# Prompt attention scores: zero-padded key tile replaced by a duplicated 64-row key tile, with the heads laid out anew over the score banks

A Trainium2 kernel in raw Bass, reviewed for correctness before it was run.

## The reference

~~~python
import math
import jax, jax.numpy as jnp
from jax import lax
import numpy as np
D_MODEL = 1024
BATCH = 1
SEQ = 512
DEPTH = 1
DEC_BATCH = 8
DEC_SEQ = 1
PAST_LEN = 1024
PAGE_SIZE = 128
LRU_WIDTH = D_MODEL // 2
LRU_BLOCKS = 8
LRU_BLOCK = LRU_WIDTH // LRU_BLOCKS
CONV_WIDTH = 4
LRU_C = 8.0
N_HEADS = 8
N_KV_HEADS = 2
HEAD_DIM = 64
Q_PER_KV = N_HEADS // N_KV_HEADS
ATTN_WIDTH = N_HEADS * HEAD_DIM
KV_WIDTH = N_KV_HEADS * HEAD_DIM
WINDOW = 128
BLOCK = 128
MIX_WIDTH = LRU_WIDTH + ATTN_WIDTH
IN_WIDTH = 2 * LRU_WIDTH + ATTN_WIDTH + 2 * KV_WIDTH
SPLITS = (LRU_WIDTH, 2 * LRU_WIDTH, 2 * LRU_WIDTH + ATTN_WIDTH, 2 * LRU_WIDTH + ATTN_WIDTH + KV_WIDTH)
N_GROUPS = 4
EXPERTS_PER_GROUP = 8
N_EXPERTS = N_GROUPS * EXPERTS_PER_GROUP
TOP_K = 2
D_EXPERT = D_MODEL // 4
DEEPNORM_ALPHA = (2.0 * DEPTH) ** 0.25
DEEPNORM_BETA = (8.0 * DEPTH) ** -0.25
LN_EPS = 1e-5
RMS_EPS = 1e-6
kernel_name = 'hymba_rglru_swa_sink_hier_moe_deepnorm_step'
def layer_norm(x, g, b):
    xf = x.astype(jnp.float32)
    mu = jnp.mean(xf, -1, keepdims=True)
    var = jnp.mean(jnp.square(xf - mu), -1, keepdims=True)
    return ((xf - mu) * lax.rsqrt(var + LN_EPS) * g + b).astype(x.dtype)
def rms_norm(x, g):
    xf = x.astype(jnp.float32)
    return (xf * lax.rsqrt(jnp.mean(xf * xf, -1, keepdims=True) + RMS_EPS) * g).astype(x.dtype)
def ada_modulation(c, w_ada, b_ada):
    m = jax.nn.silu(c) @ w_ada + b_ada
    return [t[:, None, :] for t in jnp.split(m, 6, axis=-1)]
def causal_conv(u, ctx, w, b):
    T = u.shape[1]
    up = jnp.concatenate([ctx.astype(u.dtype), u], axis=1)
    out = b + sum(w[k] * up[:, k:k + T] for k in range(CONV_WIDTH))
    return out, up[:, -(CONV_WIDTH - 1):]
def block_diag(x, w, b):
    xb = x.reshape(x.shape[:-1] + (LRU_BLOCKS, LRU_BLOCK))
    return (jnp.einsum('btnd,nde->btne', xb, w) + b).reshape(x.shape)
def rg_lru(x, h0, w_a, b_a, w_x, b_x, lam):
    xf = x.astype(jnp.float32)
    r = jax.nn.sigmoid(block_diag(xf, w_a, b_a))
    i = jax.nn.sigmoid(block_diag(xf, w_x, b_x))
    log_a = -LRU_C * r * jax.nn.softplus(-lam.astype(jnp.float32))
    a = jnp.exp(log_a)
    bterm = jnp.sqrt(-jnp.expm1(2.0 * log_a)) * (i * xf)
    def combine(e1, e2):
        a1, b1 = e1
        a2, b2 = e2
        return a1 * a2, a2 * b1 + b2
    A, Bc = lax.associative_scan(combine, (a, bterm), axis=1)
    h = A * h0.astype(jnp.float32)[:, None, :] + Bc
    return h, h[:, -1]
def sink_softmax(s, mask, sinks):
    s = jnp.where(mask, s, -jnp.inf)
    sk = sinks.astype(jnp.float32).reshape(N_KV_HEADS, Q_PER_KV)[:, :, None, None]
    sk = jnp.broadcast_to(sk, s.shape[:-1] + (1,))
    p = jax.nn.softmax(jnp.concatenate([s, sk], axis=-1), axis=-1)
    return p[..., :-1]
def window_attention_prompt(q, k, v, sinks):
    Bn, T = q.shape[:2]
    nb = T // BLOCK
    qb = q.reshape(Bn, nb, BLOCK, N_KV_HEADS, Q_PER_KV, HEAD_DIM)
    def band(z):
        zb = z.reshape(Bn, nb, BLOCK, N_KV_HEADS, HEAD_DIM)
        prev = jnp.pad(zb, ((0, 0), (1, 0), (0, 0), (0, 0), (0, 0)))[:, :-1]
        return jnp.concatenate([prev, zb], axis=2)
    kb, vb = band(k), band(v)
    s = jnp.einsum('bnqkgd,bnskd->bnkgqs', qb, kb).astype(jnp.float32) * (HEAD_DIM ** -0.5)
    qi = jnp.arange(BLOCK)[:, None]
    sj = jnp.arange(2 * BLOCK)[None, :]
    rel = BLOCK + qi - sj
    local = (rel >= 0) & (rel <= WINDOW)
    no_prev = (jnp.arange(nb)[:, None, None] == 0) & (sj[None] < BLOCK)
    mask = (local[None] & ~no_prev)[None, :, None, None]
    p = sink_softmax(s, mask, sinks)
    o = jnp.einsum('bnkgqs,bnskd->bnqkgd', p.astype(vb.dtype), vb)
    return o.reshape(Bn, T, ATTN_WIDTH)
def window_attention_sample(q, k, v, k_buf, v_buf, sinks):
    Bn, S = q.shape[:2]
    kk = jnp.concatenate([k_buf.astype(k.dtype), k], axis=1)
    vv = jnp.concatenate([v_buf.astype(v.dtype), v], axis=1)
    qg = q.reshape(Bn, S, N_KV_HEADS, Q_PER_KV, HEAD_DIM)
    s = jnp.einsum('bqkgd,bskd->bkgqs', qg, kk).astype(jnp.float32) * (HEAD_DIM ** -0.5)
    j = jnp.arange(S)[:, None]
    m = jnp.arange(WINDOW + S)[None, :]
    mask = (m >= j) & (m <= WINDOW + j)
    p = sink_softmax(s, mask, sinks)
    o = jnp.einsum('bkgqs,bskd->bqkgd', p.astype(vv.dtype), vv)
    return o.reshape(Bn, S, ATTN_WIDTH), kk[:, -WINDOW:], vv[:, -WINDOW:]
def hier_moe(h, w_group, b_group, w_router, b_router, w_gate, w_up, w_down):
    hf = h.astype(jnp.float32)
    pg = jax.nn.softmax(hf @ w_group + b_group, axis=-1)
    g_val, g_idx = lax.top_k(pg, 1)
    logits_all = jnp.einsum('btd,gde->btge', hf, w_router) + b_router
    onehot_g = jax.nn.one_hot(g_idx[..., 0], N_GROUPS, dtype=jnp.float32)
    pe = jax.nn.softmax(jnp.einsum('btge,btg->bte', logits_all, onehot_g), axis=-1)
    e_val, e_idx = lax.top_k(pe, TOP_K)
    weight = g_val * e_val / jnp.sum(e_val, -1, keepdims=True)
    expert = g_idx * EXPERTS_PER_GROUP + e_idx
    combine = jnp.sum(jax.nn.one_hot(expert, N_EXPERTS, dtype=jnp.float32) * weight[..., None], axis=-2)
    a = jnp.einsum('btd,edf->btef', h, w_gate)
    u = jnp.einsum('btd,edf->btef', h, w_up)
    z = jax.nn.silu(a) * u * combine[..., None].astype(a.dtype)
    return jnp.einsum('btef,efd->btd', z, w_down).astype(h.dtype)
def decoder_layer(x, c, conv_ctx, h0, k_buf, v_buf, lw):
    (w_ada, b_ada, w_in, conv_w, conv_b, w_rg_a, b_rg_a, w_rg_x, b_rg_x, lru_lambda, sinks,
     g_lru, g_attn, w_out, ln1_g, ln1_b, w_group, b_group, w_router, b_router,
     w_gate, w_up, w_down, ln2_g, ln2_b) = lw
    Bn, T = x.shape[:2]
    sh1, sc1, gt1, sh2, sc2, gt2 = ada_modulation(c, w_ada, b_ada)
    h = x * (1.0 + sc1) + sh1
    zin = h @ w_in
    xb, gate, q, k, v = jnp.split(zin, SPLITS, axis=-1)
    xc, conv_state = causal_conv(xb, conv_ctx, conv_w, conv_b)
    hs, h_last = rg_lru(xc, h0, w_rg_a, b_rg_a, w_rg_x, b_rg_x, lru_lambda)
    y_lru = (hs * jax.nn.gelu(gate.astype(jnp.float32))).astype(x.dtype)
    q = q.reshape(Bn, T, N_HEADS, HEAD_DIM)
    k = k.reshape(Bn, T, N_KV_HEADS, HEAD_DIM)
    v = v.reshape(Bn, T, N_KV_HEADS, HEAD_DIM)
    if k_buf is None:
        y_att = window_attention_prompt(q, k, v, sinks)
        k_new, v_new = k[:, -WINDOW:], v[:, -WINDOW:]
    else:
        y_att, k_new, v_new = window_attention_sample(q, k, v, k_buf, v_buf, sinks)
    mix = jnp.concatenate([rms_norm(y_lru, g_lru), rms_norm(y_att, g_attn)], axis=-1) @ w_out
    x = layer_norm(DEEPNORM_ALPHA * x + (1.0 + gt1) * mix, ln1_g, ln1_b)
    h = x * (1.0 + sc2) + sh2
    f = hier_moe(h, w_group, b_group, w_router, b_router, w_gate, w_up, w_down)
    x = layer_norm(DEEPNORM_ALPHA * x + (1.0 + gt2) * f, ln2_g, ln2_b)
    return x, conv_state, h_last, k_new, v_new
def setup_inputs(seed: int = 0) -> dict:
    key = jax.random.key(seed)
    ks = jax.random.split(key, 40)
    f32 = jnp.float32
    L = DEPTH
    def nrm(k, shape, scale):
        return jax.random.normal(k, shape, f32) * scale
    w_in = nrm(ks[8], (L, D_MODEL, IN_WIDTH), D_MODEL ** -0.5)
    w_in = w_in.at[..., IN_WIDTH - KV_WIDTH:].multiply(DEEPNORM_BETA)
    a_c = jax.random.uniform(ks[15], (L, LRU_WIDTH), f32, 0.9, 0.999)
    s = a_c ** (1.0 / LRU_C)
    lru_lambda = jnp.log(s) - jnp.log1p(-s)
    return {
        'x_prompt': nrm(ks[0], (BATCH, SEQ, D_MODEL), 1.0),
        'x_sample': nrm(ks[1], (DEC_BATCH, DEC_SEQ, D_MODEL), 1.0),
        'c_prompt': nrm(ks[2], (BATCH, D_MODEL), 1.0),
        'c_sample': nrm(ks[3], (DEC_BATCH, D_MODEL), 1.0),
        'state_conv': nrm(ks[4], (L, DEC_BATCH, CONV_WIDTH - 1, LRU_WIDTH), 1.0),
        'state_h': nrm(ks[5], (L, DEC_BATCH, LRU_WIDTH), 0.5),
        'cache_k': nrm(ks[6], (L, DEC_BATCH, WINDOW, N_KV_HEADS, HEAD_DIM), 1.0),
        'cache_v': nrm(ks[7], (L, DEC_BATCH, WINDOW, N_KV_HEADS, HEAD_DIM), DEEPNORM_BETA),
        'w_ada': nrm(ks[9], (L, D_MODEL, 6 * D_MODEL), 0.1 * D_MODEL ** -0.5),
        'b_ada': nrm(ks[10], (L, 6 * D_MODEL), 0.01),
        'w_in': w_in,
        'conv_w': nrm(ks[11], (L, CONV_WIDTH, LRU_WIDTH), CONV_WIDTH ** -0.5),
        'conv_b': nrm(ks[12], (L, LRU_WIDTH), 0.01),
        'w_rg_a': nrm(ks[13], (L, LRU_BLOCKS, LRU_BLOCK, LRU_BLOCK), LRU_BLOCK ** -0.5),
        'b_rg_a': nrm(ks[14], (L, LRU_BLOCKS, LRU_BLOCK), 0.01),
        'w_rg_x': nrm(ks[16], (L, LRU_BLOCKS, LRU_BLOCK, LRU_BLOCK), LRU_BLOCK ** -0.5),
        'b_rg_x': nrm(ks[17], (L, LRU_BLOCKS, LRU_BLOCK), 0.01),
        'lru_lambda': lru_lambda,
        'sinks': nrm(ks[18], (L, N_HEADS), 1.0),
        'g_lru': 1.0 + nrm(ks[19], (L, LRU_WIDTH), 0.01),
        'g_attn': 1.0 + nrm(ks[20], (L, ATTN_WIDTH), 0.01),
        'w_out': nrm(ks[21], (L, MIX_WIDTH, D_MODEL), DEEPNORM_BETA * MIX_WIDTH ** -0.5),
        'ln1_g': 1.0 + nrm(ks[22], (L, D_MODEL), 0.01),
        'ln1_b': nrm(ks[23], (L, D_MODEL), 0.01),
        'w_group': nrm(ks[24], (L, D_MODEL, N_GROUPS), D_MODEL ** -0.5),
        'b_group': nrm(ks[25], (L, N_GROUPS), 0.01),
        'w_router': nrm(ks[26], (L, N_GROUPS, D_MODEL, EXPERTS_PER_GROUP), D_MODEL ** -0.5),
        'b_router': nrm(ks[27], (L, N_GROUPS, EXPERTS_PER_GROUP), 0.01),
        'w_gate': nrm(ks[28], (L, N_EXPERTS, D_MODEL, D_EXPERT), D_MODEL ** -0.5),
        'w_up': nrm(ks[29], (L, N_EXPERTS, D_MODEL, D_EXPERT), D_MODEL ** -0.5),
        'w_down': nrm(ks[30], (L, N_EXPERTS, D_EXPERT, D_MODEL), DEEPNORM_BETA * D_EXPERT ** -0.5),
        'ln2_g': 1.0 + nrm(ks[31], (L, D_MODEL), 0.01),
        'ln2_b': nrm(ks[32], (L, D_MODEL), 0.01),
    }
def reference(x_prompt, x_sample, c_prompt, c_sample, state_conv, state_h, cache_k, cache_v,
              w_ada, b_ada, w_in, conv_w, conv_b, w_rg_a, b_rg_a, w_rg_x, b_rg_x, lru_lambda, sinks,
              g_lru, g_attn, w_out, ln1_g, ln1_b, w_group, b_group, w_router, b_router,
              w_gate, w_up, w_down, ln2_g, ln2_b):
    xp, xs = x_prompt, x_sample
    conv_p, h_p, k_p, v_p = [], [], [], []
    conv_s, h_s, k_s, v_s = [], [], [], []
    for l in range(DEPTH):
        lw = (w_ada[l], b_ada[l], w_in[l], conv_w[l], conv_b[l], w_rg_a[l], b_rg_a[l], w_rg_x[l],
              b_rg_x[l], lru_lambda[l], sinks[l], g_lru[l], g_attn[l], w_out[l], ln1_g[l], ln1_b[l],
              w_group[l], b_group[l], w_router[l], b_router[l], w_gate[l], w_up[l], w_down[l],
              ln2_g[l], ln2_b[l])
        zero_ctx = jnp.zeros((xp.shape[0], CONV_WIDTH - 1, LRU_WIDTH), xp.dtype)
        zero_h = jnp.zeros((xp.shape[0], LRU_WIDTH), jnp.float32)
        xp, cp, hp, kp, vp = decoder_layer(xp, c_prompt, zero_ctx, zero_h, None, None, lw)
        xs, cs, hs, kss, vss = decoder_layer(xs, c_sample, state_conv[l], state_h[l], cache_k[l], cache_v[l], lw)
        conv_p.append(cp); h_p.append(hp); k_p.append(kp); v_p.append(vp)
        conv_s.append(cs); h_s.append(hs); k_s.append(kss); v_s.append(vss)
    return (xp, xs,
            jnp.stack(conv_p), jnp.stack(h_p), jnp.stack(k_p), jnp.stack(v_p),
            jnp.stack(conv_s), jnp.stack(h_s), jnp.stack(k_s), jnp.stack(v_s))
_drawn_inputs = setup_inputs
def setup_inputs(seed=0):
    import zlib
    import numpy as np
    out = dict(_drawn_inputs(seed))
    spreads = {}
    factors = {'b_rg_a': 8.0,
     'b_rg_x': 8.0,
     'sinks': 6.683,
     'g_lru': 8.0,
     'g_attn': 7.782,
     'ln1_g': 3.756,
     'ln1_b': 4.549,
     'b_group': 7.217,
     'ln2_g': 33.158,
     'ln2_b': 31.742,
     'b_router': 8.0}
    for name, (base, spread) in spreads.items():
        noise = np.random.default_rng([zlib.crc32(name.encode()), seed]).standard_normal(out[name].shape)
        drawn = base * np.exp(spread * noise) if base else spread * noise
        out[name] = __import__('jax').numpy.asarray(drawn.astype(out[name].dtype))
    for name, factor in factors.items():
        out[name] = (out[name] * factor).astype(out[name].dtype)
    return out
~~~

## The kernel before

This version passed the check below.

Parts that the change does not touch are left out, as marked.

~~~python
import concourse.bass as bass
from concourse import mybir
from contextlib import ExitStack
F32 = mybir.dt.float32
BF16 = mybir.dt.bfloat16
I32 = mybir.dt.int32
U32 = mybir.dt.uint32
ALU = mybir.AluOpType
ACT = mybir.ActivationFunctionType
AX = mybir.AxisListType
P = 128
D = 1024
KD = D // P
T = 512
NS = 8
NT = T + NS
TT = T // P
HALF = 256
NC = NS + 1
W = 512
FW = W // P
INW = 1792
CW = 4
LB = 64
NH, NKV, HD = 8, 2, 64
G = NH // NKV
WIN = 128
NG, EPG, NE = 4, 8, 32
DE = 256
CAP = 64
NPAIR = NE // 2
MAXSTEP = (2 * NT + (CAP - 1) * NPAIR) // CAP
RING = 4
AHEAD = RING - 1
TURNS = (MAXSTEP + RING - 1) // RING
MINTURNS = NPAIR // RING
NSTEP = RING * TURNS + RING
ALPHA = 2.0 ** 0.25
LN_EPS = 1e-5
RMS_EPS = 1e-6
SCALE = HD ** -0.5
NEG = -1e30
NOWHERE = 1 << 20
CONV = T + CW - 1 + NS * CW
XC = CONV - (CW - 1)
S0 = T + CW - 1
XH = XC // 2
def build(nc, A, O):
    ctx = ExitStack()
    with ctx:
# ... lines 51 to 93 left out
        X = row("X", [P, RING, D], "w", 0)
        XT = row("XT", [P, 2, KD, P], "w", 16384)
# ... lines 96 to 98 left out
        yo = row("yo", [P, RING, D], "y", 0)
        kc = row("kc", [P, NS, P], "m", 0)
        kbT = row("kbT", [P, NS, WIN + 1], "m", 4096)
        vc = row("vc", [P, NS, P], "m", 8224)
        ps = row("ps", [P, 2, WIN + 1], "m", 12320)
        psT = row("psT", [P, 2, P], "m", 13376)
        qz = row("qz", [P, NS, 32], "m", 14400)
        pnd = row("pnd", [NS, 2, P], "m", 15424)
        pnm = row("pnm", [P, 2, NS], "m", 16448)
        knv = row("knv", [NS, 2, P], "m", 16512)
        klast = row("klast", [P, P], "m", 17536)
        tails = row("tails", [20, FW, P], "m", 18048)
        mod = row("mod", [P, 5, D], "m", 0)
        sq = row("sq", [P, 2 * FW, NT], "h", 0)
        smod = row("smod", [NS, 4, D], "h", 0)
        ada = row("ada", [P, 4, 2048], "r", 0)
        win = row("win", [P, 3, KD, 256], "r", 32768)
        crow = row("crow", [NC, D], "r", 57344)
        csil = row("csil", [NC, D], "r", 61440)
        fill = row("fill", [P, 2 * NSTEP], "r", 65536, I32)
        prm = row("prm", [40, P], "r", 66784)
        stt_in = row("stt_in", [32, W], "r", 67296)
        b_row = row("b_row", [P, 2, 512], "y", 4 * NT * 4)
        m_sb2 = row("m_sb2", [P, 512], "r", 32768)
        b_row2 = row("b_row2", [P, 512], "r", 34816)
        cT = row("cT", [P, KD, 32], "r", 96448)
        mT = row("mT", [P, 2, KD, NC], "r", 97472)
        qT = row("qT", [P, FW, NT], "r", 71744)
        kTz = row("kTz", [P, NKV, 2, T], "r", 57344)
        vtok = row("vtok", [P, TT, P], "r", 65536)
        kvT = row("kvT", [P, 2, NT], "r", 67584)
        PT = row("PT", [P, 2, NKV, G * P], "r", 80064)
        Pm = [row("P0", [P, NH, 2 * P], "r", 88256), row("P1", [P, NH, 2 * P], "h", 4 * NT * 4),
              row("P2", [P, NH, 2 * P], "r", 49152)]
        u = row("u", [P, 2, D], "r", 73728)
        h2 = row("h2", [P, 2, D], "r", 81920)
        h2T = row("h2T", [P, KD, NT], "r", 49152)
        wr = row("wr", [P, KD, NG + NE], "r", 94208)
        LGT = row("LGT", [NG + NE, NT], "r", 90112)
        rs = row("rs", [P, 264], "r", 96448)
        gb = row("gb", [P, D], "r", 67584)
        EXW = 2 * KD * DE + 2 * D
        GU = 2 * KD * DE
        SETS = 3
        wex = [row("wex0", [P, 2, EXW], "r", 0), row("wex1", [P, 2, EXW], "r", 8 * EXW), row("wex2", [P, 2, EXW], "x", 0)]
        yy = row("yy", [P, TT + 1, 2, D], "r", 0)
        wdiag = row("wdiag", [P, TT + 1, 2, P], "r", 65536)
        yout = row("yout", [P, 2, D], "w", 0)
        ident = small("ident", [P, P])
        mask = small("mask", [P, 2, P])
        tri = small("tri", [P, P], BF16)
        ones_bf = small("ones_bf", [P, P], BF16)
        ones = small("ones", [P, 32])
        iota_e = small("iota_e", [P, NE])
        iota_i = small("iota_i", [P, NE], I32)
        pair_id = small("pair_id", [P, TT + 1, 2, 2], I32)
        bsel = small("bsel", [P, 2, NS])
# ... lines 156 to 159 left out
        tail_in = small("tail_in", [P, FW, 20])
        sinks8 = small("sinks8", [P, 2, NH])
        sink_s = small("sink_s", [P, 2])
        mx = small("mx", [P, 2, NH])
        nb = small("nb", [P, 2, NH])
        es = small("es", [P, 2, NH])
        sums = small("sums", [P, 2, NH])
        rden = small("rden", [P, 2, NH])
        sv = small("sv", [P, 8, 2])
        rT = small("rT", [P, TT + 1, 2])
# ... lines 170 to 189 left out
        LG = row("LG", [P, TT + 1, NG + NE], "y", 11776)
# ... lines 191 to 206 left out
        B = [ctx.enter_context(nc.psum_tensor(f"B{i}", [P, 512], F32)) for i in range(8)]
        m_dram = nc.dram_tensor("m_dram", (NC, 6, D), F32).ap()
        h_dram = nc.dram_tensor("h_dram", (NT, D), F32).ap()
        x1_dram = nc.dram_tensor("x1_dram", (NT, D), F32).ap()
        y_dram = nc.dram_tensor("y_dram", (2 * NT, D), F32).ap()
        table = nc.dram_tensor("table", (2 * NSTEP * CAP, 2), I32).ap()
        def sem(name):
            return ctx.enter_context(nc.semaphore(name))
# ... lines 215 to 220 left out
        down_in = ada_in[:SETS]
        consts, kz_zero = sem("consts"), sem("kz_zero")
        csil_ready, cT_ps, cT_ready = sem("csil_ready"), sem("cT_ps"), sem("cT_ready")
        xT_ps, xT_v, xT_a, xs_ps = sem("xT_ps"), sem("xT_v"), sem("xT_a"), sem("xs_ps")
# ... lines 225 to 235 left out
        snb_ready, sexp_done, sP_ready, sPT_ps, sPT_ready, sO_ps, sO_stored = (sem(n) for n in (
            "snb_ready", "sexp_done", "sP_ready", "sPT_ps", "sPT_ready", "sO_ps", "sO_stored"))
        S_ps, S_masked, nb_ready, exp_done, rden_ready, P_ready, Pv_ready = (sem(n) for n in (
            "S_ps", "S_masked", "nb_ready", "exp_done", "rden_ready", "P_ready", "Pv_ready"))
        PT_ps, PT_ready, O_ps, O_stored = (sem(n) for n in ("PT_ps", "PT_ready", "O_ps", "O_stored"))
        sq_ready, ss_sum_ps, ms_ready, rs_ready, rT_ready = (sem(n) for n in (
# ... lines 242 to 262 left out
        ORDER = [0, 8, 1, 9, 2, 10, 3, 11, 12, 13, 4, 5, 6, 7]
        WCH = [0, 4, 1, 5, 6, 2, 3]
        GELU_AT, K_AT = 10, 8
        LAST = [max(q for q in range(len(ORDER)) if ORDER[q] // 2 == c) for c in WCH]
        HALVES = [(0, HALF), (HALF, NT - HALF)]
        TILES = [(t, P) for t in range(TT)] + [(TT, NS)]
        MIX = [(i, t, P if t < TT else NS) for i, t in enumerate([*range(TT - 1), TT, TT - 1])]
# ... lines 270 to 276 left out
        def _(sp):
# ... lines 278 to 287 left out
            for n, c in enumerate(WCH):
# ... lines 289 to 291 left out
                if n == 3:
# ... lines 293 to 299 left out
                    sp.dma_start(O[6][0, :, 0:CW - 2, :], A["state_conv"][0, :, 1:CW - 1, :]).then_inc(cache_done, 16)
            def load_expert(e, p, q, parts=(True, True)):
                got = w_in[p % SETS]
                to = wex[p % SETS]
# ... lines 304 to 313 left out
            def store_modulation(r, rows_):
                sp.wait_ge(m_ready, 2 * r)
                for g in range(4):
                    c0 = r * 2048 + g * 512
                    sp.dma_start(md[:, c0:c0 + 512], rows_[32 * g:32 * g + NC, :]).then_inc(m_stored, 16)
            store_modulation(1, m_sb[:, 1, :])
            sp.wait_ge(ylru, FW)
# ... lines 321 to 356 left out
            sp.wait_ge(x1_stored, 16 * (TT + 1))
            load_expert(4, 2, 0, (True, False))
            sp.wait_ge(X_in[AHEAD - 1], 16)
            load_expert(4, 2, 0, (False, True))
            load_expert(5, 2, 1)
            for n, a in ((3, "ln2_g"), (4, "ln2_b")):
                sp.dma_start(mod[:, n, :], A[a].broadcast_to((P, D))).then_inc(lnp_in, 16)
            sp.wait_ge(steps_ready, 1)
            def load_pair(i, j):
                last_step = sp.value_load(pend_i[0:1, bass.ds(SETS * i + (j - SETS), 1)], min_val=1, max_val=MAXSTEP)
                for half, done in enumerate((gu_ps, y_ps)):
                    sp.wait_ge(done, last_step)
                    for q in range(2):
                        load_expert(2 * SETS * i + (2 * j + q), j, q, (half == 0, half == 1))
            with sp.Fori(1, NPAIR // SETS) as i:
                for j in range(SETS):
# ... lines 373 to 393 left out
        def _(pool):
# ... lines 395 to 419 left out
            step(pool.affine_select(out=mask[:, 0, :], in_=mask[:, 0, :], compare_op=ALU.is_ge, fill=NEG, base=0,
                                    pattern=[[1, P]], channel_multiplier=-1))
            step(pool.affine_select(out=mask[:, 1, :], in_=mask[:, 1, :], compare_op=ALU.is_ge, fill=NEG, base=0,
                                    pattern=[[-1, P]], channel_multiplier=1))
            step(pool.affine_select(out=tri[:, :], in_=tri[:, :], compare_op=ALU.is_gt, fill=0.0, base=0,
                                    pattern=[[1, P]], channel_multiplier=-1))
            link(pool.affine_select(out=bsel[:, :, :], in_=bsel[:, :, :], compare_op=ALU.is_ge, fill=0.0, base=0,
                                    pattern=[[P, 2], [-32, NS]], channel_multiplier=1))
            step(pool.affine_select(out=bsel[:, :, :], in_=bsel[:, :, :], compare_op=ALU.is_ge, fill=0.0, base=31,
                                    pattern=[[-P, 2], [32, NS]], channel_multiplier=-1))
            pool.wait_ge(pool_step, steps[0])
            pool.tensor_copy(iota_e[:, :], iota_i[:, :]).then_inc(consts, 1)
            pool.dma_start(table.rearrange("(p n) w -> p (n w)", p=P), fill[:, :]).then_inc(tab_init, 16)
            for j in range(4):
                pool.dma_start(b_row[32 * j:32 * j + NC, :, :],
                               A["b_ada"].rearrange("a (r j n) -> a r j n", r=3, j=4)[:, 0:2, j, :].broadcast_to((NC, 2, 512))).then_inc(brow_in, 16)
            wa = A["w_ada"][0].rearrange("(p k) n -> p k n", k=KD)
            for j in range(KD, 3 * KD - 4):
                pool.wait_ge(ada_used, j - 3)
                if j == KD:
                    for g, a in enumerate(("w_rg_a", "w_rg_x")):
                        wv = A[a][0].rearrange("(f n) d e -> n d f e", n=2)
                        for n in range(2):
                            pool.dma_start(wrg[64 * n:64 * n + 64, g, :, 64 * n:64 * n + 64], wv[n]).then_inc(wrg_in, 16)
                pool.dma_start(ada[:, j % 4, :], wa[:, j % KD, (j // KD) * 2048:(j // KD + 1) * 2048]).then_inc(ada2_in[j % 4], 16)
                if j == 2 * KD:
                    pool.wait_ge(tab_init, 16)
                    pool.wait_ge(cT_ps, 1)
                    pool.memset(kTz[:, :, :, :], 0.0).then_inc(kz_zero, 1)
                    pool.memset(qz[:, :, :], 0.0).then_inc(kz_zero, 1)
            def late_bias_and_states():
                pool.wait_ge(win_ps, 2 * len(ORDER))
                link(pool.memset(b_row2[:, :], 0.0))
                for j in range(4):
                    pool.dma_start(b_row2[32 * j:32 * j + NC, :],
                                   A["b_ada"].rearrange("a (r j n) -> a r j n", r=3, j=4)[:, 2, j, :].broadcast_to((NC, 512))).then_inc(brow_in, 16)
                pool.wait_ge(vt_ready, 4)
                rows_ = tails[:, :, :].rearrange("r f p -> r (f p)")
                pool.dma_start(O[2][0, 0], rows_[0:3, :]).then_inc(state_done, 16)
                pool.dma_start(O[6][0, :, CW - 2, :], rows_[3:11, :]).then_inc(state_done, 16)
                pool.dma_start(O[3][0], rows_[11:12, :]).then_inc(state_done, 16)
                pool.dma_start(O[7][0], rows_[12:20, :]).then_inc(state_done, 16)
                pool.wait_ge(vt_ready, 3)
                pool.dma_start(O[4][0, 0].rearrange("w k d -> w (k d)"), klast[:, :]).then_inc(state_done, 16)
                pool.dma_start(O[5][0, 0].rearrange("w k d -> w (k d)"), vtok[:, TT - 1, :]).then_inc(state_done, 16)
                for n in range(2):
                    pool.dma_start(O[8 + n][0, :, WIN - 1].rearrange("b k d -> b (k d)"), knv[:, n, :]).then_inc(state_done, 16)
            for b in range(TT):
                keys = slice(0, 2 * P) if b else slice(P, 2 * P)
                pool.wait_ge(rden_ready, b + 1)
                for h in range(G, NH):
                    pool.tensor_scalar(Pm[b % 3][:, h, keys], Pm[b % 3][:, h, keys], rden[:, b % 2, h:h + 1], None,
                                       ALU.mult).then_inc(P_ready, 1)
                if b == 0:
                    late_bias_and_states()
            pool.wait_ge(mod_in, 16 * 5)
            for rows_, n, got in ((mod, P, None), (smod, NS, smod_in)):
# ... lines 477 to 528 left out
            for s in range(AHEAD):
                gather(s, s, s)
            turn(0, True)
            with pool.Fori(1, MINTURNS) as i:
                turn(i, False)
# ... lines 534 to 552 left out
        def _(act):
# ... lines 554 to 566 left out
            act.dma_start(stt_in[24:32, :], A["state_h"][0]).then_inc(small_in, 16)
            act.dma_start(sinks8[:, 0, :], A["sinks"].broadcast_to((P, NH))).then_inc(small_in, 16)
            act.wait_ge(consts, 1)
            for j in range(4):
                act.dma_start(sink_s[32 * j:32 * j + NH, 0:1], A["sinks"].rearrange("a h -> h a")).then_inc(small_in, 16)
            for k in range(1, KD, 2):
                act.wait_ge(xT_ps, k + 1)
# ... lines 574 to 596 left out
            def copy_cached_keys():
                for n in range(2):
                    act.wait_ge(kcT_ps, n + 1)
                    act.activation(kbT[:, 4 * n:4 * n + 4, 0:WIN], B[6 + n][:, :].rearrange("p (b w) -> p b w", w=WIN),
                                   ACT.Copy).then_inc(kcT_ready, 1)
            def sample_exponentials():
                act.wait_ge(snb_ready, 1)
                for n in range(2):
                    act.activation(sv[:, 3, n:n + 1], sink_s[:, 0:1], ACT.Exp, bias=sv[:, 2, n:n + 1]).then_inc(sexp_done, 1)
                for n in range(2):
                    act.activation(ps[:, n, :], ps[:, n, :], ACT.Exp, scale=SCALE, bias=sv[:, 2, n:n + 1],
                                   accum_out=sv[:, 4, n:n + 1]).then_inc(sexp_done, 1)
            for q, f in enumerate(ORDER):
                b0 = (q % 2) * 2
                if q < K_AT and q % 2 == 0:
                    act.wait_ge(win_ps, 2 * q + 1)
                    if f >= 2:
                        act.wait_ge(xc_ready, f - 1)
                    act.activation(xb[:, f % 2, CW - 1:CW - 1 + HALF], B[b0][:, 0:HALF], ACT.Copy).then_inc(zin_ready, 1)
                    act.wait_ge(win_ps, 2 * q + 2)
                    act.activation(xb[:, f % 2, CW - 1 + HALF:CW - 1 + T], B[b0 + 1][:, 0:T - HALF], ACT.Copy).then_inc(zin_ready, 1)
                    act.activation(xb[:, f % 2, S0 + CW - 1:CONV:CW], B[b0 + 1][:, T - HALF:NT - HALF], ACT.Copy).then_inc(zin_ready, 1)
                elif q < K_AT:
                    for h, (c0, cn) in enumerate(HALVES):
                        act.wait_ge(win_ps, 2 * q + h + 1)
                        act.activation(qT[:, f - 8, c0:c0 + cn], B[b0 + h][:, 0:cn], ACT.Copy).then_inc(q_ready, 1)
                elif q < GELU_AT:
                    if q == K_AT:
                        act.wait_ge(kz_zero, 2)
                        act.wait_ge(tab_init, 16)
                    for h, (c0, cn) in enumerate(HALVES):
                        act.wait_ge(win_ps, 2 * q + h + 1)
                        if q == K_AT:
                            cp = min(cn, T - c0)
                            for kv in range(NKV):
                                for half in range(2):
                                    act.activation(kTz[64 * half:64 * half + 64, kv, half, c0:c0 + cp],
                                                   B[b0 + h][64 * kv:64 * kv + 64, 0:cp], ACT.Copy)
                        act.activation(kvT[:, q - K_AT, c0:c0 + cn], B[b0 + h][:, 0:cn], ACT.Copy).then_inc(kv_ready, 1)
                else:
                    if q == GELU_AT:
                        act.wait_ge(lru_done, FW)
                    for h, (c0, cn) in enumerate(HALVES):
                        act.wait_ge(win_ps, 2 * q + h + 1)
                        act.activation(gel[:, q - GELU_AT, c0:c0 + cn], B[b0 + h][:, 0:cn], ACT.Gelu_apprx_tanh).then_inc(gelu_ready, 1)
                if 1 <= q <= K_AT:
                    lru_act((q - 1) // 2, (q - 1) % 2)
                if q == GELU_AT + 1:
                    copy_cached_keys()
                if q == GELU_AT + 2:
                    sample_exponentials()
            act.wait_ge(ylru, FW)
            for f in range(FW):
                act.activation(sq[:, f, :], yT[:, f, :], ACT.Square).then_inc(sq_ready, 1)
            def exps(b):
                keys = slice(0, 2 * P) if b else slice(P, 2 * P)
                act.wait_ge(nb_ready, 2 * (b + 1))
                act.activation(es[:, b % 2, :], es[:, b % 2, :], ACT.Exp).then_inc(exp_done, 1)
                for h in range(NH):
                    act.activation(Pm[b % 3][:, h, keys], Pm[b % 3][:, h, keys], ACT.Exp, scale=SCALE,
                                   bias=nb[:, b % 2, h:h + 1], accum_out=sums[:, b % 2, h:h + 1]).then_inc(exp_done, 1)
            def pt_count(b):
                return 0 if b == 0 else 2 + 4 * (b - 1)
            def evacuate_PT(b):
                first = pt_count(b)
                kbs = (0, 1) if b else (1,)
                for n, (kb, kv) in enumerate((kb, kv) for kv in range(NKV) for kb in kbs):
                    act.wait_ge(PT_ps, first + n + 1)
                    if b and n == 0:
                        act.wait_ge(O_ps, b)
                    act.activation(PT[:, kb, kv, :], B[4 + n % 2][:, :], ACT.Copy).then_inc(PT_ready, 1)
            for b in range(TT + 1):
                if b < TT:
# ... lines 670 to 721 left out
            copy_XT(0, 0)
            turn(0, True)
            with act.Fori(1, MINTURNS) as i:
                turn(i, False)
# ... lines 726 to 738 left out
        def _(dve):
# ... lines 740 to 830 left out
                o = xc[:, f % 3, :]
                dve.wait_ge(decay_ready, 2 * f + 1)
                link(dve.tensor_tensor(a2[:, :], aa[:, :], aa[:, :], ALU.mult))
                dve.wait_ge(decay_ready, 2 * f + 2)
                link(dve.scalar_tensor_tensor(out=a2[:, :], in0=a2[:, :], scalar=1.0, in1=th[:, :], op0=ALU.add, op1=ALU.mult))
                dve.tensor_scalar(a2[:, :], a2[:, :], 1e-30, None, ALU.max).then_inc(bnorm_ready, 1)
                link(dve.scalar_tensor_tensor(out=ti[:, :], in0=ti[:, :], scalar=1.0, in1=o, op0=ALU.add, op1=ALU.mult))
                dve.wait_ge(broot_ready, f + 1)
                link(dve.tensor_tensor(ti[:, :], ti[:, :], a2[:, :], ALU.mult))
                link(dve.tensor_tensor_scan(yT[:, f, 0:T], aa[:, 0:T], ti[:, 0:T], 0.0, ALU.mult, ALU.add))
                link(dve.tensor_tensor(yT[:, f, T:NT], aa[:, S0:XC:CW], stT[:, f, 24:32], ALU.mult))
                link(dve.tensor_tensor(yT[:, f, T:NT], yT[:, f, T:NT], ti[:, S0:XC:CW], ALU.add))
                dve.tensor_copy(tail_in[:, f, 11:20], yT[:, f, T - 1:NT]).then_inc(lru_done, 1)
            conv(0)
            for f in range(1, FW):
                conv(f)
                lru(f - 1)
            lru(FW - 1)
            modulation(1)
            def times_gate(f):
                dve.wait_ge(gelu_ready, 2 * (f + 1))
                dve.tensor_tensor(yT[:, f, :], yT[:, f, :], gel[:, f, :], ALU.mult).then_inc(ylru, 1)
            dve.wait_ge(vt_ps, 1)
            dve.tensor_copy(vtok[:, :, :], B[5][:, :].rearrange("p (t d) -> p t d", d=P)).then_inc(vt_ready, 1)
            dve.tensor_copy(klast[:, :], B[6][:, 0:P]).then_inc(vt_ready, 1)
            dve.tensor_copy(knv[:, :, :], B[6][0:NS, P:3 * P].rearrange("p (c d) -> p c d", d=P)).then_inc(vt_ready, 1)
            dve.wait_ge(vt_ps, 2)
            dve.tensor_copy(tails[:, :, :], B[7][0:20, :].rearrange("p (f d) -> p f d", d=P)).then_inc(vt_ready, 1)
            dve.wait_ge(kz_zero, 2)
            dve.wait_ge(q_ready, 2 * FW)
            for kv in range(NKV):
                for half in range(2):
                    dve.tensor_copy(qz[64 * kv:64 * kv + 64, :, kv * G + half:(kv + 1) * G:2].rearrange("p b i -> p i b"),
                                    qT[64 * half:64 * half + 64, 2 * kv:2 * kv + 2, T:NT]).then_inc(qz_ready, 1)
            dve.wait_ge(kv_ready, 2)
            dve.tensor_copy(kbT[:, :, WIN:WIN + 1], kvT[:, 0, T:NT].rearrange("p (b a) -> p b a", a=1)).then_inc(qz_ready, 1)
            times_gate(0)
            times_gate(1)
            dve.wait_ge(ss_ps, 1)
            sc = B[5][:, 0:2 * (WIN + 1)].rearrange("p (n w) -> p n w", w=WIN + 1)
            step(dve.tensor_copy(ps[:, :, :], sc))
            link(dve.tensor_reduce(sv[:, 0, :], sc, AX.X, ALU.max))
            link(dve.tensor_scalar(sv[:, 1, :], sv[:, 0, :], sink_s[:, 1:2], None, ALU.max))
            dve.tensor_scalar(sv[:, 2, :], sv[:, 1, :], -SCALE, None, ALU.mult).then_inc(snb_ready, 1)
            times_gate(2)
            dve.wait_ge(sexp_done, 4)
            link(dve.tensor_tensor(sv[:, 5, :], sv[:, 4, :], sv[:, 3, :], ALU.add))
            link(dve.reciprocal(sv[:, 6, :], sv[:, 5, :]))
            for n in range(2):
                link(dve.tensor_scalar(ps[:, n, :], ps[:, n, :], sv[:, 6, n:n + 1], None, ALU.mult))
                dve.tensor_scalar(pnm[:, n, :], bsel[:, n, :], ps[:, n, WIN:WIN + 1], None, ALU.mult).then_inc(sP_ready, 1)
            times_gate(3)
            def mask_rows(b):
                keys = slice(0, 2 * P) if b else slice(P, 2 * P)
                kn = 2 * P if b else P
                if b >= 3:
                    dve.wait_ge(PT_ps, 2 + 4 * (b - 3))
                for h in range(NH):
                    if h % 2 == 0:
                        dve.wait_ge(S_ps, 4 * b + h // 2 + 1)
                    dve.tensor_tensor_reduce(out=Pm[b % 3][:, h, keys], in0=B[h // 2][:, (h % 2) * kn:(h % 2 + 1) * kn],
                                             in1=mask[:, :, :].rearrange("p a k -> p (a k)")[:, keys], scale=1.0, scalar=NEG,
                                             op0=ALU.add, op1=ALU.max, accum_out=mx[:, b % 2, h:h + 1]).then_inc(S_masked, 1)
                dve.wait_ge(S_masked, NH * (b + 1))
                link(dve.tensor_tensor(mx[:, b % 2, :], mx[:, b % 2, :], sinks8[:, 1, :], ALU.max))
                dve.tensor_scalar(nb[:, b % 2, :], mx[:, b % 2, :], -SCALE, None, ALU.mult).then_inc(nb_ready, 1)
                dve.wait_ge(nb_ready, 2 * b + 1)
                dve.tensor_tensor(es[:, b % 2, :], sinks8[:, 0, :], nb[:, b % 2, :], ALU.add).then_inc(nb_ready, 1)
            def denominators(b):
                dve.wait_ge(exp_done, (NH + 1) * (b + 1))
                if b >= 2:
                    dve.wait_ge(P_ready, G * (b - 1))
                link(dve.tensor_tensor(sums[:, b % 2, :], sums[:, b % 2, :], es[:, b % 2, :], ALU.add))
                dve.reciprocal(rden[:, b % 2, :], sums[:, b % 2, :]).then_inc(rden_ready, 1)
                dve.wait_ge(rden_ready, b + 1)
                keys = slice(0, 2 * P) if b else slice(P, 2 * P)
                for h in range(G):
                    dve.tensor_scalar(Pm[b % 3][:, h, keys], Pm[b % 3][:, h, keys], rden[:, b % 2, h:h + 1], None,
                                      ALU.mult).then_inc(Pv_ready, 1)
            def store_O(b):
                dve.wait_ge(O_ps, b + 1)
                for kv in range(NKV):
                    for half in range(2):
                        i = dve.tensor_copy(yT[64 * half:64 * half + 64, FW + 2 * kv:FW + 2 * kv + 2, b * P:(b + 1) * P],
                                            B[6][64 * kv:64 * kv + 64, :].rearrange("p (g q) -> p g q", q=P)[:, half::2, :])
                        if half:
                            i.then_inc(O_stored, 1)
                        else:
                            step(i)
            for b in range(TT + 2):
# ... lines 921 to 928 left out
                if b == 1:
                    dve.wait_ge(sO_ps, 1)
                    for kv in range(NKV):
                        for half in range(2):
                            i = dve.tensor_copy(yT[64 * half:64 * half + 64, FW + 2 * kv:FW + 2 * kv + 2, T:NT].rearrange("p i b -> p b i"),
                                                B[5][64 * kv:64 * kv + 64, 0:NS * 32].rearrange("p (b h) -> p b h", h=32)[:, :, kv * G + half:(kv + 1) * G:2])
                            if half:
                                i.then_inc(sO_stored, 1)
                            else:
# ... lines 938 to 1097 left out
            copy_XT(0, 0)
            turn(0, True)
            with dve.Fori(1, MINTURNS) as i:
                turn(i, False)
# ... lines 1102 to 1124 left out
        def _(pe):
# ... lines 1126 to 1183 left out
            def project_in(q):
# ... lines 1185 to 1188 left out
                col = (ORDER[q] % 2) * P
                for h, (c0, cn) in enumerate(HALVES):
                    for k in range(KD):
                        if q == 0 and h == 0:
# ... lines 1193 to 1196 left out
                        if q == 0 and h == 1 and k == 0:
                            pe.wait_ge(h_v, 5)
                        last = pe.matmul(B[(q % 2) * 2 + h][:, 0:cn], win[:, n % 3, k, col:col + P], hT[:, k, c0:c0 + cn],
                                         start=(k == 0), stop=(k == KD - 1))
                    last.then_inc(win_ps, 1)
            def lru_gate(f, g):
# ... lines 1203 to 1206 left out
                for h in range(2):
                    if 2 * f + g:
                        pe.wait_ge(gate_tanh, 4 * f + 2 * (g - 1) + h + 1)
                    pe.matmul(B[6 + h][:, 0:XH], wrg[:, g, f, :], xc[:, f % 3, h * XH:(h + 1) * XH],
                              start=True, stop=True).then_inc(gate_ps, 1)
            def token_major():
                pe.wait_ge(kv_ready, 4)
# ... lines 1214 to 1228 left out
                    last = pe.transpose(B[6 + b // 4][:, (b % 4) * P:(b % 4 + 1) * P], kc[:, b, :], ident[:, :])
                    if b % 4 == 3:
                        last.then_inc(kcT_ps, 1)
            def sample_scores():
                pe.wait_ge(kcT_ready, 2)
                pe.wait_ge(qz_ready, 5)
                for b in range(NS):
                    j = b % 4
                    c0 = (b // 4) * (WIN + 1)
                    last = pe.matmul(B[5][32 * j:32 * j + 32, c0:c0 + WIN + 1], qz[:, b, :], kbT[:, b, :], start=True, stop=True)
                last.then_inc(ss_ps, 1)
            for q in range(len(ORDER)):
                project_in(q)
                if q == GELU_AT:
                    token_major()
                if q == GELU_AT + 1:
                    cached_keys()
                if q == GELU_AT + 2:
                    sample_scores()
                if 1 <= q <= K_AT:
                    lru_gate((q - 1) // 2, (q - 1) % 2)
                if 1 <= q <= KD:
                    modulation([KD + q - 1])
            def scores(b):
                k0 = max(0, b - 1) * P
                kn = (b + 1) * P - k0
                for p in range(NH // 2):
                    if b:
                        pe.wait_ge(S_masked, NH * (b - 1) + 2 * p + 2)
                    pe.matmul(B[p][:, 0:2 * kn], qT[:, p, b * P:(b + 1) * P], kTz[:, p // 2, :, k0:k0 + kn],
                              start=True, stop=True).then_inc(S_ps, 1)
            def pt_count(b):
                return 0 if b == 0 else 2 + 4 * (b - 1)
            def weigh(b):
                first = pt_count(b)
                kbs = (0, 1) if b else (1,)
                n = 0
                for kv in range(NKV):
                    pe.wait_ge(P_ready if kv else Pv_ready, G * (b + 1))
                    for kb in kbs:
                        if first + n >= 2:
                            pe.wait_ge(PT_ready, first + n - 1)
                        for g in range(G):
                            last = pe.transpose(B[4 + n % 2][:, g * P:(g + 1) * P],
                                                Pm[b % 3][:, kv * G + g, kb * P:(kb + 1) * P], ident[:, :])
                        last.then_inc(PT_ps, 1)
                        n += 1
                if b:
                    pe.wait_ge(O_stored, 2 * b)
                pe.wait_ge(PT_ready, first + n)
                for kb in kbs:
                    for kv in range(NKV):
                        last = pe.matmul(B[6][64 * kv:64 * kv + 64, :], vtok[:, b - 1 + kb, 64 * kv:64 * kv + 64],
                                         PT[:, kb, kv, :], start=(kb == kbs[0]), stop=(kb == 1))
                last.then_inc(O_ps, 1)
            evacuated(GELU_AT + 2)
            evacuated(GELU_AT + 3)
            scores(0)
            pe.wait_ge(sP_ready, 2)
# ... lines 1288 to 1294 left out
            for b in range(NS):
                pe.matmul(B[5][:, 32 * b:32 * b + 32], knv[:, 1, :], pnd[:, b // 4, 32 * (b % 4):32 * (b % 4) + 32], start=True, stop=False)
                last = pe.matmul(B[5][:, 32 * b:32 * b + 32], vc[:, b, :], psT[:, b // 4, 32 * (b % 4):32 * (b % 4) + 32],
                                 start=False, stop=True)
            last.then_inc(sO_ps, 1)
            pe.wait_ge(m_ready, 2)
# ... lines 1301 to 1307 left out
            def first_lru_part(c):
                for f in range(FW):
                    last = pe.matmul(B[c][:, :], yT[:, f, 0:P], wout[:, f, c * 512:(c + 1) * 512], start=(f == 0), stop=(f == FW - 1))
                if c:
                    last.then_inc(L_ps, 1)
            pe.wait_ge(S_masked, NH * TT)
            pe.wait_ge(yg_ready, FW)
            pe.wait_ge(wout_in, 16)
# ... lines 1316 to 1351 left out
            def transpose_h2(i, t, n):
# ... lines 1353 to 1358 left out
                for k in range(KD):
                    last = pe.transpose(B[4 + k // 4][:, (k % 4) * P:(k % 4) * P + n], h2[0:n, i % 2, k::KD], ident[0:n, 0:n])
                    if k % 4 == 3:
                        last.then_inc(h2T_ps, 1)
            def logits(bank, c0, cn):
                for k in range(KD):
                    last = pe.matmul(B[bank][0:NG + NE, 0:cn], wr[:, k, :], h2T[:, k, c0:c0 + cn], start=(k == 0), stop=(k == KD - 1))
                last.then_inc(lgT_ps, 1)
            project_out(*MIX[0], groups=(1,))
# ... lines 1368 to 1389 left out
            for t in range(TT + 1):
                for t2 in range(t):
                    pe.matmul(B[7][:, t * NE:(t + 1) * NE], ones_bf[:, :], hot[:, t2, :], start=(t2 == 0), stop=False)
                last = pe.matmul(B[7][:, t * NE:(t + 1) * NE], tri[:, :], hot[:, t, :], start=(t == 0), stop=True)
            last.then_inc(rank_ps, 1)
            def transpose_X(j, i, half):
                for k in range(4 * half, 4 * half + 4):
                    last = pe.transpose(B[half][:, (k % 4) * P:(k % 4 + 1) * P], X[:, j, k::KD], ident[:, :])
                last.then_inc(XT_ps, 1)
            def turn(i, peeled):
# ... lines 1400 to 1437 left out
            transpose_X(0, 0, 1)
            turn(0, True)
            with pe.Fori(1, MINTURNS) as i:
                turn(i, False)
# ... lines 1442 to 1455 left out
_INS = ["x_prompt", "x_sample", "c_prompt", "c_sample", "state_conv", "state_h", "cache_k", "cache_v", "w_ada", "b_ada",
# ... lines 1457 to 1459 left out
_OUTS = [(1, T, D), (NS, 1, D), (1, 1, CW - 1, W), (1, 1, W), (1, 1, WIN, NKV, HD), (1, 1, WIN, NKV, HD),
         (1, NS, CW - 1, W), (1, NS, W), (1, NS, WIN, NKV, HD), (1, NS, WIN, NKV, HD)]
def kernel(**inputs):
    import numpy as np
# ... lines 1464 to 1467 left out
    for name in _INS:
        a = np.ascontiguousarray(inputs[name])
        arrays[f"in_{name}"] = a
        A[name] = nc.dram_tensor(f"in_{name}", a.shape, mybir.dt.from_np(a.dtype), kind="ExternalInput").ap()
    for i, shape in enumerate(_OUTS):
        O.append(nc.dram_tensor(f"out_{i}", shape, F32, kind="ExternalOutput").ap())
# ... lines 1474 to 1477 left out
~~~

## The change

The score matmuls used to contract over 128 partitions against `kTz`, half of which was zeros, so that one matmul gave two heads. The change stores each KV head's keys in both partition halves of a smaller `kT2` and issues two 64-row matmuls per head pair, one on each half of the PE array. Even heads go to `B[0]` and `B[1]`, odd heads to `B[2]` and `B[3]`, so the two row tiles never share a PSUM bank. The zero fill of the key tile and its semaphore count go away, and the row-masking reads follow the new layout.

~~~diff
--- before.py
+++ after.py
@@ -123,9 +123,9 @@
         b_row2 = row("b_row2", [P, 512], "r", 34816)
         cT = row("cT", [P, KD, 32], "r", 96448)
         mT = row("mT", [P, 2, KD, NC], "r", 97472)
         qT = row("qT", [P, FW, NT], "r", 71744)
-        kTz = row("kTz", [P, NKV, 2, T], "r", 57344)
+        kT2 = row("kT2", [P, NKV, T], "r", 57344)
         vtok = row("vtok", [P, TT, P], "r", 65536)
         kvT = row("kvT", [P, 2, NT], "r", 67584)
         PT = row("PT", [P, 2, NKV, G * P], "r", 80064)
         Pm = [row("P0", [P, NH, 2 * P], "r", 88256), row("P1", [P, NH, 2 * P], "h", 4 * NT * 4),
@@ -444,9 +444,8 @@
                 pool.dma_start(ada[:, j % 4, :], wa[:, j % KD, (j // KD) * 2048:(j // KD + 1) * 2048]).then_inc(ada2_in[j % 4], 16)
                 if j == 2 * KD:
                     pool.wait_ge(tab_init, 16)
                     pool.wait_ge(cT_ps, 1)
-                    pool.memset(kTz[:, :, :, :], 0.0).then_inc(kz_zero, 1)
                     pool.memset(qz[:, :, :], 0.0).then_inc(kz_zero, 1)
             def late_bias_and_states():
                 pool.wait_ge(win_ps, 2 * len(ORDER))
                 link(pool.memset(b_row2[:, :], 0.0))
@@ -621,17 +620,16 @@
                         act.wait_ge(win_ps, 2 * q + h + 1)
                         act.activation(qT[:, f - 8, c0:c0 + cn], B[b0 + h][:, 0:cn], ACT.Copy).then_inc(q_ready, 1)
                 elif q < GELU_AT:
                     if q == K_AT:
-                        act.wait_ge(kz_zero, 2)
                         act.wait_ge(tab_init, 16)
                     for h, (c0, cn) in enumerate(HALVES):
                         act.wait_ge(win_ps, 2 * q + h + 1)
                         if q == K_AT:
                             cp = min(cn, T - c0)
                             for kv in range(NKV):
                                 for half in range(2):
-                                    act.activation(kTz[64 * half:64 * half + 64, kv, half, c0:c0 + cp],
+                                    act.activation(kT2[64 * half:64 * half + 64, kv, c0:c0 + cp],
                                                    B[b0 + h][64 * kv:64 * kv + 64, 0:cp], ACT.Copy)
                         act.activation(kvT[:, q - K_AT, c0:c0 + cn], B[b0 + h][:, 0:cn], ACT.Copy).then_inc(kv_ready, 1)
                 else:
                     if q == GELU_AT:
@@ -855,9 +853,9 @@
             dve.tensor_copy(klast[:, :], B[6][:, 0:P]).then_inc(vt_ready, 1)
             dve.tensor_copy(knv[:, :, :], B[6][0:NS, P:3 * P].rearrange("p (c d) -> p c d", d=P)).then_inc(vt_ready, 1)
             dve.wait_ge(vt_ps, 2)
             dve.tensor_copy(tails[:, :, :], B[7][0:20, :].rearrange("p (f d) -> p f d", d=P)).then_inc(vt_ready, 1)
-            dve.wait_ge(kz_zero, 2)
+            dve.wait_ge(kz_zero, 1)
             dve.wait_ge(q_ready, 2 * FW)
             for kv in range(NKV):
                 for half in range(2):
                     dve.tensor_copy(qz[64 * kv:64 * kv + 64, :, kv * G + half:(kv + 1) * G:2].rearrange("p b i -> p i b"),
@@ -887,9 +885,9 @@
                     dve.wait_ge(PT_ps, 2 + 4 * (b - 3))
                 for h in range(NH):
                     if h % 2 == 0:
                         dve.wait_ge(S_ps, 4 * b + h // 2 + 1)
-                    dve.tensor_tensor_reduce(out=Pm[b % 3][:, h, keys], in0=B[h // 2][:, (h % 2) * kn:(h % 2 + 1) * kn],
+                    dve.tensor_tensor_reduce(out=Pm[b % 3][:, h, keys], in0=B[2 * (h % 2) + h // 4][:, (h // 2 % 2) * kn:(h // 2 % 2 + 1) * kn],
                                              in1=mask[:, :, :].rearrange("p a k -> p (a k)")[:, keys], scale=1.0, scalar=NEG,
                                              op0=ALU.add, op1=ALU.max, accum_out=mx[:, b % 2, h:h + 1]).then_inc(S_masked, 1)
                 dve.wait_ge(S_masked, NH * (b + 1))
                 link(dve.tensor_tensor(mx[:, b % 2, :], mx[:, b % 2, :], sinks8[:, 1, :], ALU.max))
@@ -1253,11 +1251,13 @@
                 k0 = max(0, b - 1) * P
                 kn = (b + 1) * P - k0
                 for p in range(NH // 2):
                     if b:
-                        pe.wait_ge(S_masked, NH * (b - 1) + 2 * p + 2)
-                    pe.matmul(B[p][:, 0:2 * kn], qT[:, p, b * P:(b + 1) * P], kTz[:, p // 2, :, k0:k0 + kn],
-                              start=True, stop=True).then_inc(S_ps, 1)
+                        pe.wait_ge(S_masked, NH * (b - 1) + 2 * (p | 1) + 2)
+                    for half in range(2):
+                        last = pe.matmul(B[2 * half + p // 2][:, (p % 2) * kn:(p % 2 + 1) * kn], qT[64 * half:64 * half + 64, p, b * P:(b + 1) * P],
+                                         kT2[64 * half:64 * half + 64, p // 2, k0:k0 + kn], start=True, stop=True)
+                    last.then_inc(S_ps, 1)
             def pt_count(b):
                 return 0 if b == 0 else 2 + 4 * (b - 1)
             def weigh(b):
                 first = pt_count(b)
~~~

## The check

The check is the build for the chip, then a run in the instruction-level simulator with its race detector on. The run must end, and the outputs must be finite and agree with the reference within bounds. The ways it can end:

A. it passes
B. a data race: two accesses to the same memory (SBUF, PSUM or DRAM) that nothing orders, a PSUM bank conflict among them
C. a semaphore race: a wait that different increments can meet, or an increment or clear that is not ordered with a wait and can change what the wait sees
D. deadlock or hang: instructions wait on each other for ever, whether the build finds the cycle, the simulator stops, or the run times out
E. NaN or inf turns up in an output or on the way
F. wrong values: finite, but they differ from the reference by more than the check allows
G. a read of memory that was never written or still holds another tile's data, or an access out of bounds
H. the build refuses the kernel: no space, an operand or instruction that the hardware rules do not allow, or a check of the builder such as low-precision accumulation
I. the chip stops the program with an error

## The review, before the run

**1. Score banks `B[0]` to `B[3]`: PE writes against DVE reads. This place deserves the least trust.**

Before, pair p owned bank `B[p]`. `S_ps = 4b+p+1` therefore meant that the whole bank was finished.

Now pair p writes `B[2 * half + p // 2]` at columns `(p % 2) * kn`. Pairs 0 and 1 share B0 and B2; pairs 2 and 3 share B1 and B3.

The next block's PE side was adapted: `pe.wait_ge(S_masked, NH * (b - 1) + 2 * (p | 1) + 2)`. At b=1 both p=0 and p=1 wait for 4, and p=2 and p=3 wait for 8. All readers of a bank in block b-1 are done before block b writes it. This also covers the change of `kn` from 128 to 256.

The DVE side was not adapted: `dve.wait_ge(S_ps, 4 * b + h // 2 + 1)`. Trace b=1, kn=256:
- PE p=0 writes B0[0:256] and B2[0:256], and `S_ps` becomes 5.
- DVE h=0 waits for 5, then reads B0[:, 0:256]; h=1 reads B2[:, 0:256].
- PE p=1 waits for `S_masked >= 4`, which p=0 already needed. It goes straight on to write B0[256:512] and B2[256:512].

Nothing orders the p=1 matmuls with the reads of heads 0 and 1. At b=0 the PE has no `S_masked` wait in the loop at all. The same holds for p=3 against heads 4 (B1) and 5 (B3), in every block.

The columns are disjoint, so the values are right. The accesses are still a TensorE write and a VectorE read of one bank in all four quadrants. The Trainium skill's PSUM page says this collides even at different columns and must be guarded by bank and quadrant. The rest of the visible kernel keeps that rule: four transposes fill a bank before one increment (`PT_ps`, `XT_ps`, `h2T_ps`), and `ss_ps` is raised once after all eight matmuls. A wait of `4 * b + (h // 2 | 1) + 1` would have closed the gap.

**2. Two row tiles in flight.** Half 0 writes only B0 and B1, half 1 only B2 and B3. Different row tiles never meet in a bank within `scores`. The increment is on half 1, the later matmul, and matmuls complete in order. Safe.

**3. Head mapping.** With h = 2p+half, PE uses bank `2*half + p//2` and column `(p%2)*kn`. DVE reads `B[2 * (h % 2) + h // 4]` at `(h // 2 % 2) * kn`. They agree for all eight heads. The largest column end is 512, one full bank.

**4. Written bits.** `start=True` for p=1 clears bits in the shared bank but not data, and no group accumulates. `sample_scores` already puts two such groups in each quadrant of B5. Safe.

**5. `kT2` contents.** ACT writes both partition halves for each kv. `cp` is 256 for both column halves, so all 512 keys are written and no zeros are needed. `kv_ready` follows the writes on ACT, and PE waits `kv_ready >= 4` in `token_major` before `scores(0)`. Safe.

**6. `kT2` memory.** It occupies r 57344 to 61440, over `crow`. The removed `kz_zero` wait had covered reuse of that space. ACT still waits for `win_ps >= 17`. Those projections depend on the modulation, which depends on `csil` and hence on `crow` having been read. Safe as far as the visible code shows.

**7. `kz_zero`.** One increment remains, from the `qz` memset, and DVE waits for 1. No other waiter is visible. Safe.

**8. Deadlock.** Within `mask_rows`, the PE wait for 4 or 8 heads of block b-1 depends only on `S_ps` counts already issued for that block. None.

**9. Operands and numerics.** `qT` and `kT2` slices start at the same partition, 0 or 64, with K=64, M=128 and N of 128 or 256 in fp32. Only zero products are dropped. Safe.

**10. Later users of B0 and B1.** `first_lru_part` follows `pe.wait_ge(S_masked, NH * TT)`. Safe.

The remaining route to a pass is a detector that compares byte ranges only and ignores banks.

A 0.21, B 0.71, C 0.01, D 0.01, E 0.01, F 0.02, G 0.01, H 0.01, I 0.01

Forecast: B

## The result

The version failed with a data race.

~~~text
PsumBankConflict: PSUM bank conflict (core 0): DVE READ(B0) and the earlier PE WRITE(B0) both use PSUM bank 0, partitions 0-31, and nothing orders them: the earlier instruction is PE instruction #395 and engine DVE is only synchronized with PE instructions through #394. Two engines may not access one 2048-byte PSUM bank within the same 32-partition quadrant at the same time, reads included and whether or not their bytes overlap (here partitions 0-127 on PE and 0-127 on DVE): the bank is one single-ported RAM per partition and the hardware does not arbitrate. On trn2 the NEFF runs to completion and NRT reports TRAINIUM_NC_ERROR_TYPE_PSUM_COLLISION (NRT_EXEC_COMPLETED_WITH_ERR, code 1004), a colliding read can return corrupted data and a colliding Activation or DVE write is mostly dropped; measured for every pairing of a PE write, an Activation read or write and a DVE read or write in one block, clean across quadrants and across banks. Order the two with a semaphore wait, or put them on different banks. (neuron-cc's scheduler fences such pairs, in a pass concourse does not run; Tile serializes the accesses to each PSUM bank.)
Prior Instruction I-3073 :  PE Matmult out=[dt.float32@B0_set+128:[[512, 128], [1, 128]]] in=[dt.float32@kT2_96_set:[[1024, 64], [1, 128]], dt.float32@qT_95_set+520:[[2080, 64], [1, 128]]] start_tensor_calc=True stop_tensor_calc=True tile_size=(64, 128) tile_position=(0, 0) 
Current Instruction I-1889 : DVE TENSOR_TENSOR_REDUCE_ADD_MAX wait:S[S_ps]>=1 out=[dt.float32@P0_100_set+128:[[2048, 128], [1, 128]], dt.float32@mx_132_set:[[16, 128], [1, 1]]] in=[dt.float32@B0_set:[[512, 128], [1, 128]], dt.float32@mask_117_set+128:[[256, 128], [1, 128]], -1000000000000000000000000000000, 1] isa_opcode=174 verify=True op_name=TENSOR_TENSOR_REDUCE_ADD_MAX rd1_en=True subdim=0 shape=CustomDveShape.TTSS imm2=0.0 row=1 perf_max=0 stateful=False 
  Fi
~~~

## The repair

A later version passed the same check. Against the failing version:

~~~diff
--- before.py
+++ after.py
@@ -878,20 +878,20 @@
                 link(dve.tensor_scalar(ps[:, n, :], ps[:, n, :], sv[:, 6, n:n + 1], None, ALU.mult))
                 dve.tensor_scalar(pnm[:, n, :], bsel[:, n, :], ps[:, n, WIN:WIN + 1], None, ALU.mult).then_inc(sP_ready, 1)
             times_gate(3)
             def mask_rows(b):
                 keys = slice(0, 2 * P) if b else slice(P, 2 * P)
                 kn = 2 * P if b else P
                 if b >= 3:
                     dve.wait_ge(PT_ps, 2 + 4 * (b - 3))
                 for h in range(NH):
-                    if h % 2 == 0:
-                        dve.wait_ge(S_ps, 4 * b + h // 2 + 1)
+                    if h % 4 == 0:
+                        dve.wait_ge(S_ps, 4 * b + h // 2 + 2)
                     dve.tensor_tensor_reduce(out=Pm[b % 3][:, h, keys], in0=B[2 * (h % 2) + h // 4][:, (h // 2 % 2) * kn:(h // 2 % 2 + 1) * kn],
                                              in1=mask[:, :, :].rearrange("p a k -> p (a k)")[:, keys], scale=1.0, scalar=NEG,
                                              op0=ALU.add, op1=ALU.max, accum_out=mx[:, b % 2, h:h + 1]).then_inc(S_masked, 1)
                 dve.wait_ge(S_masked, NH * (b + 1))
                 link(dve.tensor_tensor(mx[:, b % 2, :], mx[:, b % 2, :], sinks8[:, 1, :], ALU.max))
                 dve.tensor_scalar(nb[:, b % 2, :], mx[:, b % 2, :], -SCALE, None, ALU.mult).then_inc(nb_ready, 1)
                 dve.wait_ge(nb_ready, 2 * b + 1)
                 dve.tensor_tensor(es[:, b % 2, :], sinks8[:, 0, :], nb[:, b % 2, :], ALU.add).then_inc(nb_ready, 1)
             def denominators(b):
~~~

## Why

**The fault.** The change moved the head pairs over the score banks, but the DVE wait still counted as if each pair had a bank to itself. In `scores`, pair p now writes `B[2 * half + p // 2][:, (p % 2) * kn:(p % 2 + 1) * kn]`. Pairs 0 and 1 therefore share B0 and B2, and pairs 2 and 3 share B1 and B3. `mask_rows` kept `dve.wait_ge(S_ps, 4 * b + h // 2 + 1)`, which waits for head h's own pair only. Before the change that was enough, because one matmul did all of a block's writing to `B[p]` and raised `S_ps`.

**The order of events.** The two printed instructions can be placed by their operands.
- The PE write goes to B0 at column 128, 128 columns wide. Its `qT` operand starts at element 520, which is one pair further on (NT = 520), and its tile position is (0, 0). That is block 0, p = 1, half 0.
- The DVE read takes B0 from column 0, 128 wide. It writes P0 at 128 and waits for `S_ps` >= 1. That is block 0, h = 0, and 4·0 + 0 + 1 = 1.

`S_ps` reaches 1 with the half-1 matmul of p = 0. DVE is then synchronized with the PE only up to that point, which fits the message's "through #394". The next matmul is #395, p = 1 half 0, into the same bank and all four quadrants.

Nothing holds #395 back either. At b = 0 the PE loop has no `S_masked` wait. In later blocks p = 0 and p = 1 wait for the same count, 8(b-1) + 4, so p = 1 follows p = 0 at once. The columns [0:128] and [128:256] do not overlap, but the rule goes by bank and quadrant.

By the code shown (the loops that call `scores` and `mask_rows` are left out) the same gap lies between p = 1 half 1 and head 1 in B2, and between p = 3 and heads 4 and 5 in B1 and B3, in every block. Only the B0 case is printed, since it stopped the run.

**The repair.** Its two changed lines are the whole cure. `if h % 4 == 0` with `4 * b + h // 2 + 2` makes h = 0 wait for 4b + 2, when pairs 0 and 1 are both done, and h = 4 wait for 4b + 4, when pairs 2 and 3 are done. DVE thus reads a bank only after its last writer in the block.

Heads 1 to 3 and 5 to 7 follow on the same engine under the same waits. The other direction was already guarded by `2 * (p | 1) + 2`, which holds the PE until all four heads of a bank pair have been read. No cycle arises in the code shown: inside `scores` the matmuls that raise `S_ps` to 4b + 2 and 4b + 4 wait on heads of block b-1, and the repaired version ran to its end.

This orders the accesses themselves; it does not merely silence the check. The repair touched neither the layout, nor `kT2`, nor the `kz_zero` count of 1, and that version passed. So those parts of the change held up under this check.

**Not settled.** The runs do not show what the later DVE start costs, or whether the 64-row matmuls gain time. Going back to one bank per pair would put two row tiles into one bank, which the bank layout was arranged to avoid (not run).

## On a chip

Yes, where the two accesses overlap in time: the Trainium skill's PSUM page reports a TensorE write and a VectorE read in one bank and quadrant as a hardware error, disjoint columns included. The run completes with status 1004 and the colliding read can return wrong data, so the score rows that DVE copies out could be corrupted. This rests on that page and on the tool message; this kernel was not run on a chip.

## The review in hindsight

The review was right in letter and cause. The deciding step was to list which pairs share a bank under the new index, and then to set that list against both semaphores: `S_masked`, which the change had adapted, and `S_ps`, which it had not. It also held to the bank-and-quadrant rule although the columns are disjoint.

The fix it proposed, `4 * b + (h // 2 | 1) + 1`, gives 4b + 2 for heads 0 to 3 and 4b + 4 for heads 4 to 7. Those are the values of the repair that passed.

One gap, not an error, is the choice of trip. The worked trace is block 1, while the reported conflict is in block 0, where no `S_masked` wait is made in the PE loop at all. The review noted that missing wait in one sentence but did not work block 0 out with its own numbers (kn = 128, `S_ps` >= 1), which would have foretold the operands of the two printed instructions.

## What to carry to other kernels

When a change repacks PSUM outputs so that several producers share a bank, recount the waits in both directions. A read must be ordered with every other engine's write to its bank and quadrant, not just with the writer of its own columns: here the reader waits for the bank's last writer in the block, and the next block's writer waits for the last reader. Disjoint columns do not help: on trn2 two engines must be ordered for each bank and 32-partition quadrant. If one direction of a semaphore pair was adapted to the new layout, check that its counterpart was adapted as well.
